# A change to a kernel

A Trainium2 kernel in raw Bass. Each change is traced through the code before it is run; then its result is given, and at the end why.

## The inputs

From the reference program:

~~~python
D_MODEL = 1024
BATCH = 1
SEQ = 512
DEPTH = 1
GRID_W = 64
CTX_LEN = 256
MIX_WIDTH = D_MODEL
POOL_WIDTH = MIX_WIDTH // 2
N_POOL_GROUPS = 4
POOL_GROUP_DIM = POOL_WIDTH // N_POOL_GROUPS
POOL_WINDOWS = (2, 4, 8, 16)
ATTN_WIDTH = MIX_WIDTH - POOL_WIDTH
N_HEADS = 8
HEAD_DIM = ATTN_WIDTH // N_HEADS
NA_KH = 8
NA_KW = 16
NA_QB = 16
NA_KB = 32
NA_NCB = GRID_W // NA_QB
D_FF = 4 * D_MODEL
N_MOD = 6
EPS = 1e-6
N_MEM = 256
MLA_HEADS = 4
QK_NOPE = 128
QK_ROPE = 64
QK_HEAD = QK_NOPE + QK_ROPE
V_HEAD = 128
Q_LORA = 384
KV_LORA = 256
ROPE_THETA = 10000.0
Q_BLOCK = 128
HG_HEADS = 4
HG_DK = 128
HG_DV = 128
HG_CHUNK = 64
MEM_HEADS = 4
MEM_HEAD_DIM = 128
MLA_WIDTH = MLA_HEADS * V_HEAD
HG_KWIDTH = HG_HEADS * HG_DK
HG_WIDTH = HG_HEADS * HG_DV
MEM_WIDTH = MEM_HEADS * MEM_HEAD_DIM
MIX_WIDTH_2 = MLA_WIDTH + HG_WIDTH + MEM_WIDTH
D_FF_2 = -(-8 * D_MODEL // (3 * 256)) * 256
IN_WIDTH = Q_LORA + KV_LORA + QK_ROPE + 2 * HG_KWIDTH + 2 * HG_WIDTH + MEM_WIDTH
def setup_inputs(seed=0):
    out = dict(first_inputs(seed))
    for name, value in second_inputs(seed + 1).items():
        if name != "x":
            out[name + "_2"] = value
    return out
def setup_inputs(seed=0):
    import zlib
    import numpy as np
    out = dict(_drawn_inputs(seed))
    spreads = {}
    factors = {'rpb': 8.0,
     'q_a_norm_2': 3.98,
     'mla_q_norm_2': 4.108,
     'mla_k_norm_2': 4.073,
     'hg_lb_logits_2': 8.0,
     'hg_out_norm_2': 4.307,
     'mem_q_norm_2': 3.57,
     'mla_out_norm_2': 3.622,
     'mem_out_norm_2': 3.83,
     'norm_ffn_2': 2.766}
    for name, (base, spread) in spreads.items():
        noise = np.random.default_rng([zlib.crc32(name.encode()), seed]).standard_normal(out[name].shape)
        drawn = base * np.exp(spread * noise) if base else spread * noise
        out[name] = __import__('jax').numpy.asarray(drawn.astype(out[name].dtype))
    for name, factor in factors.items():
        out[name] = (out[name] * factor).astype(out[name].dtype)
    return out
~~~

## The kernel

This version passes the check below. Parts that the changes do not touch are left out, as marked.

~~~python
import itertools
from collections import namedtuple
import numpy as np
import concourse.bass as bass
from concourse import mybir
F32 = mybir.dt.float32
F32R = mybir.dt.float32r
U8 = mybir.dt.uint8
I32 = mybir.dt.int32
ALU = mybir.AluOpType
ACT = mybir.ActivationFunctionType
AX = mybir.AxisListType.X
# ... lines 13 to 16 left out
NROW = 4
CB = 8
# ... lines 19 to 21 left out
    at = 0
# ... lines 23 to 31 left out
O_ID, O_PERM, O_NA, O_CAUSAL, O_INVF, NCST = 0, 128, 256, 1024, 1152, 1153
WIDE = {"w_in": (12, 16), "w_mem_kv_2": (4, 8), "w_in_2": (14, 18), "w_ukv_2": (4, 8)}
HALF = {"w_mlp_out": 16, "w_down_2": 11, "w_out_2": 4}
def plan_weights():
    plan = []
    def tile(name, m, ks, raw=False):
        plan.extend((name, k, m, raw) for k in ks)
    def wide(name, m0, ks):
# ... lines 40 to 48 stand in the diff
    group([("w_in", m) for m in range(6)], range(8))
    for m in range(6, 12):
        tile("w_in", m, range(8))
    wide("w_in", 12, range(8))
    group([("w_out", m) for m in range(4)], range(8))
# ... lines 54 to 57 left out
    for half in range(2):
# ... lines 59 to 80 left out
    for half in range(2):
# ... lines 82 to 94 left out
def _wide(name, m):
    lo, hi = WIDE.get(name, (0, 0))
    return lo <= m < hi
def _tables():
    place, split, count, final = {}, {}, [], {}
    for at, b in enumerate(PLAN):
# ... lines 101 to 106 left out
    for at, b in enumerate(PLAN):
# ... lines 108 to 114 left out
PLACE, SPLIT, COUNT, RAISED = _tables()
SPLIT_AT = list(SPLIT)
FIRST, PAIRS = 8, 24
ROW_PLACE = [p % NROW if p < 20 else 2 + p % 2 for p in range(PAIRS)]
def row_turn(p):
    return ROW_PLACE[:p + 1].count(ROW_PLACE[p])
# ... lines 121 to 133 left out
        self.engine, self.met = engine, {}
    def wait_ge(self, sem, value):
        if value > self.met.get(sem.name, 0):
            self.engine.wait_ge(sem, value)
            self.met[sem.name] = value
SIGNALS = (
# ... lines 140 to 154 left out
    "lat qp qp_sq qp_g kg k_sq kg_g rope_mm rope qn qn_sq q_n kn kn_sq k_n col col_sb vl_mm vl_a vl_v "
    "mix2_hi mix2 part x2_s x2 ga silu_g gm gu x_out"
).split()
Signals = namedtuple("Signals", SIGNALS)
def before(**stages):
# ... lines 160 to 172 stand in the diff
def rooted(name):
    return 2 * ROOTS.index(name) + 2
def logged(name):
    return 2 * ROOTS.index(name) + 1
def summed(name):
    return SUMMED.index(name) + 1
# ... lines 179 to 194 left out
KS = (0, 64, 192, 256)
def _banks():
    of, n = {}, 0
# ... lines 198 to 208 left out
    for half in range(2):
# ... lines 210 to 220 left out
    for half in range(2):
# ... lines 222 to 225 left out
BANK = _banks()
def build(nc, xt, xn, ctxt, memt, pos, wall, vec, cst, invc, hmask, rpbw, poolw, out):
# ... lines 228 to 230 left out
    row_in = (s.rows0, s.rows1, s.rows2, s.rows3)
    K = 1024
    base = 16512
    def at(name, offset, shape, dt=F32):
        return nc.alloc_sbuf_tensor_at(name, shape, dt, offset=base + offset)
    xT = at("xT", 0, [128, 8, 512])
    hH = at("hH", 16 * K, [128, 8, 512], F32R)
    hL = at("hL", 32 * K, [128, 8, 512], F32R)
# ... lines 239 to 241 left out
    tm = [at("tmp", (88 + 2 * i) * K, [128, 512]) for i in range(4)]
    rs = [at("rs", (96 + 2 * i) * K, [128, 512]) for i in range(2)]
    acc = [at("acc", (100 + 2 * i) * K, [128, 512]) for i in range(2)]
    t0 = 104 * K
    cs = at("cst", t0, [128, NCST])
    vecs = at("vecs", t0 + 4672, [128, NVEC])
    ones = at("ones", t0 + 5312, [128, 128])
    mod = at("mod", t0 + 5824, [128, 48, 2])
    coef = at("coef", t0 + 6208, [128, 5, 8])
# ... lines 251 to 253 left out
    R = t0 + 6656
# ... lines 255 to 258 left out
    hcH = at("hcH", R, [128, 8, 256], F32R)
    hcL = at("hcL", R + 8 * K, [128, 8, 256], F32R)
    vE = at("vE", R + 16 * K, [128, 4, 512])
    xc = vE[:, :, :].rearrange("p a (b t) -> p (a b) t", t=256)
    qT = at("qT", R + 24 * K, [128, 4, 512])
    kT = at("kT", R + 32 * K, [128, 4, 512])
    kcT = at("kcT", R + 40 * K, [128, 4, 256])
    vO = at("vO", R + 44 * K, [128, 3, 512])
    vC = at("vC", R + 50 * K, [128, 2, 512])
    up = at("up", R + 54 * K, [128, 4, 528])
    Q = R + 54 * K + 8448
    xq = at("xq", Q, [128, 8, 512])
# ... lines 271 to 277 stand in the diff
    bra = [at("bra", Q + 2880 * i, [128, 720]) for i in range(2)]
    bms = [at("bms", Q + 5760 + 3 * K * i, [128, 3, 256]) for i in range(2)]
    P1 = [at("P", Q + 11904 + 2 * K * i, [128, 512]) for i in range(3)]
    PT1 = [at("PTs", Q + 18048 + 2 * K * i, [128, 512]) for i in range(2)]
    kvM = at("kvM", R, [128, 4, 512])
# ... lines 283 to 292 left out
    Z = R + 30 * K
# ... lines 294 to 296 left out
    hm = at("hm", Z + 32 * K, [128, 8, 128], U8)
# ... lines 298 to 325 left out
    bank = [nc.alloc_psum_tensor(f"bank{i}", [128, 512], F32)[:, :] for i in range(8)]
    STAT = bank[7]
# ... lines 328 to 330 left out
    def vcs(name):
        p, n = VEC[name]
        return vecs[:, p:p + n]
    def view(ap, off, dims):
        return bass.AP(ap.tensor, ap.offset + off, [list(ap.ap[0])] + dims)
    ident = cs[:, O_ID:O_ID + 128]
    perm = cs[:, O_PERM:O_PERM + 128]
    cc = vcs("cc")
# ... lines 339 to 344 left out
    def turns():
        n = 0
        while True:
# ... lines 348 to 354 stand in the diff
        pe = Queue(nc.tensor)
        matmul, transpose = nc.tensor.matmul, nc.tensor.transpose
        freed = [None] * 8
        def claim(b):
            if freed[b]:
                pe.wait_ge(*freed[b])
            return bank[b]
        def weights(name, k, m, width=1):
# ... lines 363 to 365 left out
            lo, hi = p % CB * 128, (p % CB + width) * 128
# ... lines 367 to 371 left out
        def tile(name, m, ks, outs, part=None):
            for n, k in enumerate(ks):
# ... lines 374 to 376 left out
                for o, x in outs:
                    x_h, x_l, sem, value = x(k)
                    pe.wait_ge(sem, value)
                    mm = products(o, w_h, w_l, x_h, x_l, n == 0, n == len(ks) - 1)
                if raise_:
                    mm.then_inc(s.product, 1)
        def group(tiles, ks, x, outs, beside=None):
            for n, k in enumerate(ks):
                x_h, x_l, sem, value = x(k)
                pe.wait_ge(sem, value)
                for (name, m), o in zip(tiles, outs):
                    w_h, w_l, raise_ = weights(name, k, m)
                    mm = products(o, w_h, w_l, x_h, x_l, n == 0, n == len(ks) - 1)
                    if raise_:
                        mm.then_inc(s.product, 1)
                    if beside is not None:
                        beside(k, m)
        def rows(name, m0, ks, tokens, outs, beside=None):
            for n, k in enumerate(ks):
                w_h, w_l, raise_ = weights(name, k, m0, 4)
                for x, o in zip(tokens, outs):
                    x_h, x_l, sem, value = x(k)
                    pe.wait_ge(sem, value)
                    matmul(o, x_h, w_h, start=n == 0, stop=False)
                    matmul(o, x_h, w_l, start=False, stop=False)
                    mm = matmul(o, x_l, w_h, start=False, stop=n == len(ks) - 1)
                if raise_:
                    mm.then_inc(s.product, 1)
                if beside is not None:
                    beside(k)
        def statistic(name, parts, n=512):
            o = claim(7)
            for i, (sq, lo, hi) in enumerate(parts):
                mm = matmul(o[:, 0:n], ones[lo:hi, :], sq, start=i == 0, stop=i == len(parts) - 1)
            mm.then_inc(s.summed, 1)
            freed[7] = s.root, logged(name)
        def scores(a, i, parts):
            o = claim(a.sc(i))
            for lhsT, rhs, c0, c1, first, last in parts:
                mm = matmul(o[:, c0:c1], lhsT, rhs, start=first, stop=last)
            mm.then_inc(s.scores, 1)
            freed[a.sc(i)] = s.expd, a.base + i + 1
        def turn(a, i):
            o = claim(a.pt(i))
            pe.wait_ge(s.scaled, a.base + i + 1)
            for c in range(0, a.w(i), 128):
                mm = transpose(o[:, c:c + 128], a.P[i % 3][:, c:c + 128], ident)
            mm.then_inc(s.turned, 1)
            freed[a.pt(i)] = s.turned_sb, a.base + i + 1
        def weigh(a, i, o, values):
            pe.wait_ge(s.turned_sb, a.base + i + 1)
# ... lines 428 to 452 stand in the diff
            for j in range(8):
                mm = matmul(o[:, j:j + 1], macc[sec % 2][:, 128 * j:128 * j + 128], ones[:, 0:1], start=True, stop=True)
# ... lines 455 to 485 stand in the diff
            if m >= 6:
                tile("w_in", m, range(8), [(claim(BANK["w_in", m]), X1)])
            freed[BANK["w_in", m]] = s.q, m - 3
        for m in range(8, 12):
            b, b2, b3 = BANK["w_in", m], BANK["ctx", m], BANK["pool", m - 8]
            tile("w_in", m, range(8), [(claim(b), X1), (claim(b2)[:, 0:256], XC)])
# ... lines 492 to 498 left out
            freed[b3] = s.pool_y, g + 1
        late_columns(2)
# ... lines 501 to 510 stand in the diff
            pe.wait_ge(s.q, h // 2 + 1)
            pe.wait_ge(s.k, 2 * (h // 2) + 2)
            q_ = qT[r0:r0 + 64, h // 2, 128 * nb:128 * nb + 128]
            scores(near, i, [(q_, kT[r0:r0 + 64, h // 2, ks:ks + 256], 0, 256, True, True),
                             (q_, kcT[r0:r0 + 64, h // 2, :], 256, 512, True, True)])
        def near_values(i):
            h, nb = divmod(i, 4)
            r0, ks, b = 64 * (h % 2), KS[nb], near.o(i)
            if i % 8 == 0:
# ... lines 520 to 534 stand in the diff
            if 0 <= i - 3 < near.n:
                near_values(i - 3)
            if i in (4, 9):
                late_columns(3 if i == 4 else 4)
        def MX(k):
            return hH[:, k, :], hL[:, k, :], s.mix, MIXED[k]
        group([("w_out", m) for m in range(4)], range(8), MX, [claim(BANK["w_out", m]) for m in range(4)])
        for m in range(4):
            freed[BANK["w_out", m]] = s.y_sq, m + 1
        for m in range(4, 8):
# ... lines 545 to 548 left out
            if m == 5:
                pe.wait_ge(s.add_v, ADD_V.m + 7)
# ... lines 551 to 561 left out
        outs = [claim(BANK["mem_v", i]) for i in range(2)]
# ... lines 563 to 567 left out
        freed[7] = s.root, logged("pre_mlp")
# ... lines 569 to 572 left out
        for half in range(2):
# ... lines 574 to 596 left out
        group(fs, range(8), X3, [claim(BANK[t]) for t in fs])
# ... lines 598 to 827 left out
        for half in range(2):
# ... lines 829 to 848 left out
    def scalar_program():
# ... lines 850 to 852 left out
        held = [None] * 4
        def ahead(name, k, m, chunks=NHL):
            nonlocal split_n
            while split_n < reach(name, k, m, chunks):
                i = split_n
                c = SPLIT_AT[i]
                n = sum(b is not None for b in PLAN[c * CB:c * CB + CB]) * 128
                act.wait_ge(raw_in[i % NRAW], 16 * (i // NRAW + 1))
                if i >= NHL:
                    act.wait_ge(s.product, chunk_done(i - NHL))
                activation(wH[i % NHL][:, 0:n], raw[i % NRAW][:, 0:n], ACT.Copy).then_inc(s.w_hi, 1)
                split_n += 1
        def room(t):
            if held[t]:
                act.wait_ge(*held[t])
        def copy(dst, src, sem, scale=None):
            if scale is None:
                activation(dst, src, ACT.Copy).then_inc(sem, 1)
            else:
                activation(dst, src, ACT.Copy, scale=scale).then_inc(sem, 1)
        def root(name, features, dst, n=512, from_=None):
            if from_ is None:
                act.wait_ge(s.summed, summed(name))
            else:
                act.wait_ge(*from_)
            activation(dst[:, 0:n], STAT[:, 0:n], ACT.Ln, bias=eps[:, 0:1], scale=1.0 / features).then_inc(s.root, 1)
            act.wait_ge(s.root, logged(name))
            activation(dst[:, 0:n], dst[:, 0:n], ACT.Exp, scale=-0.5).then_inc(s.root, 1)
        def square(dst, src, sem):
            activation(dst, src, ACT.Square).then_inc(sem, 1)
        def exponent(a, i):
            g, w = a.base + i, a.w(i)
            act.wait_ge(s.top, g + 1)
            act.wait_ge(s.turned, max(a.base, g - 2))
            activation(a.P[i % 3][:, 0:w], bank[a.sc(i)][:, 0:w], ACT.Exp, bias=small[i % 6][:, 0:1], scale=a.scale,
                       accum_out=small[i % 6][:, 1:2]).then_inc(s.expd, 1)
        def turned(a, i):
            g, w = a.base + i, a.w(i)
            act.wait_ge(s.turned, g + 1)
            act.wait_ge(s.weighed, max(a.base, g - 1))
# ... lines 893 to 942 stand in the diff
                ahead("w_in", 7, m)
            act.wait_ge(s.product, done("w_in", 7, m))
            if m < 4:
                activation(up[:, m, 8:520].rearrange("p (r c) -> p c r", c=64),
                           bank[BANK["w_in", m]].rearrange("p (c r) -> p c r", r=8), ACT.Copy).then_inc(s.u, 1)
            elif m < 8:
                copy(qT[:, m - 4, :], bank[BANK["w_in", m]], s.q, 0.125)
            else:
                copy(kT[:, m - 8, :], bank[BANK["w_in", m]], s.k)
                copy(kcT[:, m - 8, :], bank[BANK["ctx", m]][:, 0:256], s.k)
# ... lines 953 to 977 stand in the diff
            n = i // 8
            act.wait_ge(s.weighed, i + 1)
            act.wait_ge(s.mix, max(0, MIXED[4 + n - 1]) if n else 0)
            activation(tm[0][:, :].rearrange("p (r c) -> p c r", c=64),
# ... lines 982 to 990 stand in the diff
            if 0 <= i - 3 < near.n:
                near_out(i - 3)
            if i % 4 == 1 and i < 16:
                g = i // 4
                act.wait_ge(s.pool_y, g + 1)
                copy(hH[:, g, :], up[:, g, 0:512], s.hi)
            if i in (10, 18, 26):
                ahead("w_out", (i - 10) // 4, 0, 1)
        def mixer_tile(m):
# ... lines 1000 to 1003 left out
            if m == 0:
                act.wait_ge(s.summed, summed("x"))
# ... lines 1006 to 1071 left out
        for half in range(2):
# ... lines 1073 to 1372 left out
        for half in range(2):
# ... lines 1374 to 1387 left out
    def vector_program():
        dve = Queue(nc.vector)
        tt, ts, stt = nc.vector.tensor_tensor, nc.vector.tensor_scalar, nc.vector.scalar_tensor_tensor
        late_n = 0
        def rest(low, src, high, sem):
            tt(low, src, high.bitcast(F32), ALU.subtract).then_inc(sem, 1)
        def late_rows(n):
            nonlocal late_n
            for _ in range(n):
                (sec, k), pair = divmod(late_n, 8), FIRST + late_n // 2
                place = ROW_PLACE[pair]
# ... lines 1399 to 1402 left out
                if k == 0:
                    dve.wait_ge(s.mod_sum, max(0, sec - 1))
                    ts(sums, w, ck, None, ALU.mult).then_inc(s.mod_acc, 1)
                else:
                    dve.wait_ge(s.mod_acc, late_n)
                    stt(out=sums, in0=w, scalar=ck, in1=sums, op0=ALU.mult, op1=ALU.add).then_inc(s.mod_acc, 1)
                late_n += 1
        def late_vector(sec):
            dve.wait_ge(s.mod_sum, sec - 1)
            tt(mod[:, 8 * sec:8 * sec + 8, 0], STAT[:, 0:8], vcs("b_mod")[:, 8 * sec:8 * sec + 8],
               ALU.add).then_inc(s.mod_late, 1)
        def top(a, i):
            g, w = a.base + i, a.w(i)
            b, sm = bank[a.sc(i)], small[i % 6]
            nc.vector.tensor_reduce(sm[:, 0:1], b[:, 0:w], AX, ALU.max, negate=True).then_inc(
                s.biased if a.scale != 1.0 else s.top, 1)
        def normalize(a, i):
# ... lines 1420 to 1422 left out
            dve.wait_ge(s.recip, g + 1)
            ts(a.P[i % 3][:, 0:w], a.P[i % 3][:, 0:w], sm[:, 2:3], None, ALU.mult).then_inc(s.scaled, 1)
# ... lines 1425 to 1480 stand in the diff
            src, length, step, i = up[:, g, :], 528, 1, 0
            dve.wait_ge(s.u, g + 1)
            dve.wait_ge(s.pad, 2)
            while step < w:
                o = pa[i % 2][:, 0:length - step]
                dve.wait_ge(s.pooled, n)
                tt(o, src[:, 0:length - step], src[:, step:length], ALU.add).then_inc(s.pooled, 1)
                src, length, step, i, n = pa[i % 2], length - step, 2 * step, i + 1, n + 1
            lo = w // 2
            dve.wait_ge(s.pooled, n)
            dve.wait_ge(s.pool_in, 32)
# ... lines 1492 to 1518 stand in the diff
        window(2)
        late_rows(4)
        window(3)
# ... lines 1522 to 1541 stand in the diff
                late_vector(3 if i == 6 else 4)
        late_rows(8)
        dve.wait_ge(s.mod_late, 3)
        tt(coef[:, 2, :], mod[:, 16:24, 0], vcs("g_post_mix"), ALU.mult).then_inc(s.coef_b, 1)
        stt(out=coef[:, 3, :], in0=mod[:, 32:40, 0], scalar=1.0, in1=vcs("g_pre_mlp"), op0=ALU.add,
            op1=ALU.mult).then_inc(s.coef_b, 1)
        for j in range(1, 8):
            dve.wait_ge(s.m_sq, j + 1)
            if j > 1:
                dve.wait_ge(s.add_v, ADD_V.m + j - 1)
            tt(acc[1][:, 0:256], acc[1][:, 0:256], tm[2 + j % 2][:, 0:256], ALU.add).then_inc(s.add_v, 1)
        late_vector(5)
        dve.wait_ge(s.root, rooted("mem"))
        dve.wait_ge(s.mix, 8)
        for j in range(9):
            if j < 8:
                if j >= 2:
                    dve.wait_ge(s.rest_g if j % 2 else s.rest_v, REST.hm + j // 2)
                stt(out=tm[j % 2][:, 0:256], in0=xm[:, j, :], scalar=vc("norm_mem_2", j), in1=rs[0][:, 0:256],
                    op0=ALU.mult, op1=ALU.mult).then_inc(s.full, 1)
# ... lines 1562 to 1618 left out
        for half in range(2):
# ... lines 1620 to 1907 left out
        for half in range(2):
# ... lines 1909 to 1922 left out
            for m in range(8):
                dve.wait_ge(s.product, done("w_down_2", 11 * half + 10, m))
                tt(xT[:, m, :], xT[:, m, :], bank[BANK["w_down_2", 8 * half + m]], ALU.add).then_inc(s.x_out, 1)
    def gpsimd_program():
        pool = Queue(nc.gpsimd)
        tt = nc.gpsimd.tensor_tensor
        split_n = 0
        def ahead(name, k, m, chunks=NHL):
            nonlocal split_n
            while split_n < reach(name, k, m, chunks):
                i = split_n
                c = SPLIT_AT[i]
                n = sum(b is not None for b in PLAN[c * CB:c * CB + CB]) * 128
                pool.wait_ge(s.w_hi, i + 1)
                tt(wL[i % NHL][:, 0:n], raw[i % NRAW][:, 0:n], wH[i % NHL][:, 0:n].bitcast(F32),
                   ALU.subtract).then_inc(s.w_lo, 1)
                split_n += 1
        def rest(low, src, high, sem):
            tt(low, src, high.bitcast(F32), ALU.subtract).then_inc(sem, 1)
# ... lines 1942 to 1977 stand in the diff
            pool.wait_ge(bias_in[h % 2], 16 * (h // 2 + 1))
            pool.wait_ge(s.cst_in, 16)
            if h >= 2:
                pool.wait_ge(s.biased, 4 * (h - 1))
            for n, j0 in enumerate((16, 8, 0)):
                src = bra[h % 2][:, :].rearrange("p (j f) -> p j f", f=15)[:, 16 - j0:48 - j0, 0:8][:, ::-1, ::-1]
                tt(bms[h % 2][:, n, :].rearrange("p (j f) -> p j f", f=8), src,
                   cs[:, O_NA + 256 * n:O_NA + 256 * n + 256].rearrange("p (j f) -> p j f", f=8),
                   ALU.add).then_inc(s.bias, 1)
# ... lines 1987 to 1990 left out
        for i in range(near.n + 3):
            if i % 8 == 2 and i > 2:
                n = i // 8 - 1
                pool.wait_ge(s.hi, HI.mix + MIXED[4 + n])
# ... lines 1995 to 2023 left out
        for half in range(2):
# ... lines 2025 to 2153 left out
        for half in range(2):
# ... lines 2155 to 2165 left out
    def sync_program():
        sp = Queue(nc.sync)
        def bias_load(h):
            if h >= 2:
                sp.wait_ge(s.bias, 3 * (h - 1))
            nc.sync.dma_start(bra[h % 2][:, :], rpbw[h]).then_inc(bias_in[h % 2], 16)
        def rows_load(*pairs):
# ... lines 2173 to 2179 stand in the diff
                                  ).then_inc(row_in[ROW_PLACE[p]], 16)
        def weights_load(i):
            if i >= NRAW:
                sp.wait_ge(s.w_lo, i - NRAW + 1)
# ... lines 2184 to 2198 stand in the diff
                bias_load(1)
            if i == first_out + 2:
                sp.wait_ge(s.v_a, 2)
                sp.wait_ge(s.v_v, 2)
                for n in range(3):
                    for h in range(2):
                        nc.sync.dma_start(vO[64 * h:64 * h + 64, n, :],
                                          vE[64 - 64 * h:128 - 64 * h, n + h, :]).then_inc(s.vo_in, 16)
                bias_load(2)
                bias_load(3)
            if i == first_out + NRAW:
                for h in range(4, 8):
                    bias_load(h)
                sp.wait_ge(s.mod_acc, 24)
                nc.sync.dma_start(xT[:, :, :], xn).then_inc(s.xn_in, 16)
            if i == first_out + NRAW + NHL:
                sp.wait_ge(s.weighed, 32)
                rows_load(20, 21, 22, 23)
            if i == first_f + NRAW:
                sp.wait_ge(s.lo, LO.b + 32)
                for n in range(2):
                    nc.sync.dma_start(tm[n][:, :], hmask[:, 4 * n:4 * n + 4, :].rearrange("p l t -> p (l t)")
                                      ).then_inc(row_in[n], 16)
# ... lines 2222 to 2237 left out
def _constants():
    cst = np.zeros((128, NCST), np.float32)
# ... lines 2240 to 2244 left out
    for n, (nb, c0) in enumerate(((0, 0), (1, 8), (3, 32))):
# ... lines 2246 to 2282 left out
    mats.update(w_in_2=w2, w_uq_2=uq, w_ukv_2=ukv)
# ... lines 2284 to 2305 left out
    cst, invc, hmask = _constants()
# ... lines 2307 to 2324 left out
~~~

## The check

Each version is built for the chip and then run in the instruction-level simulator with its race detector on. The run must end, and the outputs must be finite and agree with the reference within bounds. A version can fail by a data race, a semaphore race, a deadlock, NaN or inf, wrong values, a read of memory that it has not written, or a refusal by the build. The simulator fills memory that was never written with NaN and refuses most reads of bytes that still belong to an earlier tile.

## Change 1, to the kernel above

~~~diff
--- before.py
+++ after.py
@@ -40,9 +40,9 @@
         plan.extend((name, k, m0 + j, False) for k in ks for j in range(4))
     def group(tiles, ks):
         plan.extend((name, k, m, False) for k in ks for name, m in tiles)
-    for half in range(2):
+    for quarter in range(4):
         for k in range(8):
-            plan.extend(("w_mod", k, 8 * sec + 4 * half + j, True) for sec in range(2) for j in range(4))
+            plan.extend(("w_mod", k, 8 * sec + 2 * quarter + j, True) for sec in range(2) for j in range(2))
     for sec in range(2, 6):
         for k in range(8):
             plan.extend(("w_mod", k, 8 * sec + j, True) for j in range(8))
@@ -160,13 +160,16 @@
     n = [0, *itertools.accumulate(stages.values())]
     return namedtuple("Before", stages)(*n[:-1])
 SQ = before(x=8, c=8, xt=8, f=8, h3=8, lat=5, om=4, x2=12)
-ADD_V = before(x=3, c=7, m=7, h3=7)
-ADD_G = before(x=3, y=7, f=7, lat=3, om=3, x2=10)
-HI = before(h1=8, hc=8, mix=8, hm=8, h2=8, b=32, h3=8, lat=5, ml=4, h4=8, fb=22)
+ADD_V = before(c=7, m=7, h3=7)
+ADD_G = before(y=7, f=7, lat=3, om=3, x2=10)
+HI = before(first=16, mix=8, hm=8, h2=8, b=32, h3=8, lat=5, ml=4, h4=8, fb=22)
 MULT = before(hc=8, h2=8)
-FULL = before(h1=8, hc=8, hm=8, h2=8)
-REST = before(h1=4, hc=4, hm=4, h2=4)
+FULL = before(first=16, hm=8, h2=8)
+REST = before(first=8, hm=4, h2=4)
 LO = before(b=32, h3=8, lat=5, ml=4, h4=8, fb=22)
+NORMS = [("x", 0), ("x", 2), ("x", 4), ("ctx", 0), ("ctx", 2), ("x", 6), ("ctx", 4), ("ctx", 6)]
+def normed(which, j):
+    return NORMS.index((which, j - j % 2))
 ROOTS = ("x ctx mem mix pre_mlp mk0 mk1 mk2 mk3 post_mlp h3 mq0 mq1 mq2 mq3 hg0 hg1 hg2 hg3 lq lk q0 q1 q2 q3 "
          "k0 k1 k2 k3 om ol ffn").split()
 SUMMED = [n for n in ROOTS if n != "pre_mlp"]
@@ -271,7 +274,8 @@
     rows_ = [at("rows", at_, [128, 2, CB * 128]) for at_ in (0, 8 * K, Q + 18176, R + 46 * K)]
     mrow = [at("mrow", R + (24 + 2 * i) * K, [128, 512]) for i in range(2)]
     cond = at("cond", R + 28 * K, [128, 8, 32])
-    sel = at("sel", R + 29 * K, [128, 4])
+    sel = at("sel", R + 29 * K, [128, 3, 2])
+    xsq = at("xsq", R, [128, 8, 512])
     pa = [at("pa", Q + 2112 * i, [128, 528]) for i in range(2)]
     icn = at("icn", Q + 4224, [128, 4, 512])
     pw = at("pw", Q + 4224 + 8 * K, [128, 4, 128])
@@ -348,7 +352,7 @@
             yield n % 4
             n += 1
     NA = namedtuple("NA", "n base w sc pt o P PT scale")
-    near = NA(32, 0, lambda i: 512, lambda i: 4 + i % 3, lambda i: 2 + i % 2, lambda i: i // 8 % 2, P1, PT1, 1.0)
+    near = NA(32, 0, lambda i: 512, lambda i: 4 + (i + 2) % 3, lambda i: 2 + i % 2, lambda i: i // 8 % 2, P1, PT1, 1.0)
     memory = NA(16, MEM0, lambda i: 256, lambda i: i % 2, lambda i: 2, lambda i: 3, P2, PT2, 128.0 ** -0.5)
     latent = NA(16, LAT0, lambda i: 128 * (i % 4 + 1), lambda i: (0, 1, 6)[i % 3], lambda i: 2, lambda i: 3, P3, PT3, 192.0 ** -0.5)
     def tensor_program():
@@ -428,25 +432,25 @@
             for n, v in enumerate(values):
                 mm = matmul(o, v, a.PT[i % 2][:, 128 * n:128 * n + 128], start=n == 0, stop=n == len(values) - 1)
             mm.then_inc(s.weighed, 1)
-        def first_rows(n):
-            half, k = divmod(n, 8)
-            p = ROW_PLACE[n // 2]
-            pe.wait_ge(row_in[p], 16 * row_turn(n // 2))
+        def first_rows(p):
+            quarter, half = divmod(p, 2)
+            place = ROW_PLACE[p]
+            pe.wait_ge(row_in[place], 16 * row_turn(p))
             pe.wait_ge(s.silu_c, 1)
-            pe.wait_ge(s.mod_row, half)
-            for i in range(2):
-                g = 32 * (2 * i + k % 2)
-                mm = matmul(bank[6][g:g + 32, :], cond[:, k, :], rows_[p][:, n % 2, 512 * i:512 * i + 512],
-                            start=k < 2, stop=k >= 6)
+            pe.wait_ge(s.mod_row, quarter)
+            for i in range(4):
+                mm = matmul(bank[6][32 * i:32 * i + 32, :], cond[:, 4 * half + i, :],
+                            rows_[place][:, i // 2, 512 * (i % 2):512 * (i % 2) + 512], start=half == 0, stop=half == 1)
             mm.then_inc(s.mod_mm, 1)
-        def first_columns(half):
+        def first_columns(quarter):
             o = claim(7)
             pe.wait_ge(s.sel, 3)
-            pe.wait_ge(s.mod_row, half + 1)
+            pe.wait_ge(s.mod_row, quarter + 1)
             for j in range(4):
-                mm = matmul(o[:, 4 * j:4 * j + 4], mrow[half][:, 128 * j:128 * j + 128], sel[:, :], start=True, stop=True)
+                mm = matmul(o[:, 2 * j:2 * j + 2], mrow[quarter % 2][:, 128 * j:128 * j + 128], sel[:, 2, :], start=True,
+                            stop=True)
             mm.then_inc(s.mod_col, 1)
-            freed[7] = s.mod_ab, 2 * half + 2
+            freed[7] = s.mod_ab, quarter + 1
         def late_columns(sec):
             o = claim(7)
             pe.wait_ge(s.mod_acc, 8 * (sec - 1))
@@ -455,31 +459,31 @@
             mm.then_inc(s.mod_sum, 1)
             freed[7] = s.mod_late, sec - 1
         pe.wait_ge(s.ones, 3)
-        for n in range(4):
-            first_rows(n)
-        pe.wait_ge(s.add_g, ADD_G.x + 3)
-        pe.wait_ge(s.add_v, ADD_V.x + 3)
-        statistic("x", [(acc[0][:, :], 0, 128), (acc[1][:, :], 0, 128)])
-        for n in range(4, 8):
-            first_rows(n)
+        o = claim(7)
+        for j in range(8):
+            pe.wait_ge(s.sq, SQ.x + j + 1)
+            mm = matmul(o, ones[:, :], xsq[:, j, :], start=j == 0, stop=j == 7)
+        mm.then_inc(s.summed, 1)
+        freed[7] = s.root, logged("x")
+        first_rows(0)
+        first_rows(1)
         first_columns(0)
-        freed[6] = s.mod_row, 2
+        freed[6] = s.mod_row, 4
         def X1(k):
-            return hH[:, k, :], hL[:, k, :], s.rest_g if k % 2 else s.rest_v, REST.h1 + k // 2 + 1
+            return hH[:, k, :], hL[:, k, :], s.rest_g if k % 2 else s.rest_v, REST.first + normed("x", k) + 1
         def XC(k):
-            return hcH[:, k, :], hcL[:, k, :], s.rest_g if k % 2 else s.rest_v, REST.hc + k // 2 + 1
-        def second_half(k, m):
-            if (k, m) in ((0, 5), (1, 2), (1, 5), (2, 2)):
-                n = 8 + 2 * ((0, 5), (1, 2), (1, 5), (2, 2)).index((k, m))
-                first_rows(n)
-                first_rows(n + 1)
-            if (k, m) == (3, 0):
-                first_columns(1)
-            if (k, m) == (6, 5):
+            return hcH[:, k, :], hcL[:, k, :], s.rest_g if k % 2 else s.rest_v, REST.first + normed("ctx", k) + 1
+        def other_quarters(k, m):
+            if k in (0, 2, 4) and m == 3:
+                first_rows(k + 2)
+                first_rows(k + 3)
+            if k in (0, 2, 4) and m == 5:
+                first_columns(k // 2 + 1)
+            if (k, m) == (3, 3):
                 pe.wait_ge(s.add_v, ADD_V.c + 7)
                 statistic("ctx", [(acc[1][:, 0:256], 0, 128)], 256)
         first = [("w_in", m) for m in range(6)]
-        group(first, range(8), X1, [claim(BANK[t]) for t in first], second_half)
+        group(first, range(8), X1, [claim(BANK[t]) for t in first], other_quarters)
         for m in range(4):
             freed[BANK["w_in", m]] = s.u, m + 1
         for m in range(4, 8):
@@ -501,10 +505,14 @@
         def tokens(h_h, h_l, x, n):
             return [lambda k, i=i: (h_h[:, k, 128 * i:128 * i + 128], h_l[:, k, 128 * i:128 * i + 128], *x(k)[2:])
                     for i in range(n)]
-        outs = [claim(i) for i in range(6)]
-        rows("w_in", 12, range(8), tokens(hH, hL, X1, 4) + tokens(hcH, hcL, XC, 2), outs)
-        for i in range(6):
-            freed[i] = (s.v_a if i % 2 else s.v_v), i // 2 + 1
+        def first_scores(k):
+            if k == 6:
+                near_scores(0)
+        def value_rows_of_first():
+            outs = [claim(i) for i in range(6)]
+            rows("w_in", 12, range(8), tokens(hH, hL, X1, 4) + tokens(hcH, hcL, XC, 2), outs, first_scores)
+            for i in range(6):
+                freed[i] = (s.v_a if i % 2 else s.v_v), (2, 2, 3, 3, 1, 1)[i]
         def near_scores(i):
             h, nb = divmod(i, 4)
             r0, ks = 64 * (h % 2), KS[nb]
@@ -520,15 +528,17 @@
                 claim(b)
             pe.wait_ge(s.v_a, 3)
             pe.wait_ge(s.v_v, 3)
-            pe.wait_ge(s.vo_in, 96)
+            if ks % 128:
+                pe.wait_ge(s.vo_in, 96)
             local = [(vE, ks // 128 + n) if ks % 128 == 0 else (vO, (ks - 64) // 128 + n) for n in range(2)]
             v_ = [a[:, n, 64 * h:64 * h + 64] for a, n in local]
             v_ += [vC[:, n, 64 * h:64 * h + 64] for n in range(2)]
             weigh(near, i, bank[b][r0:r0 + 64, 128 * nb:128 * nb + 128], v_)
             if i % 8 == 7:
                 freed[b] = s.attended, i // 8 + 1
+        value_rows_of_first()
         for i in range(near.n + 3):
-            if i < near.n:
+            if 0 < i < near.n:
                 near_scores(i)
             if 0 <= i - 2 < near.n:
                 turn(near, i - 2)
@@ -893,50 +903,55 @@
             copy(a.PT[i % 2][:, 0:w], bank[a.pt(i)][:, 0:w], s.turned_sb)
         nc.scalar.dma_start(vecs[:, :], vec).then_inc(s.vec_in, 16)
         nc.scalar.dma_start(cs[:, 0:O_NA], cst[:, 0:O_NA]).then_inc(s.ident_in, 16)
-        act.wait_ge(s.ones, 3)
-        act.wait_ge(s.vec_in, 16)
-        activation(cond[:, :, 0:2], cc.rearrange("p (k c) -> p k c", c=2), ACT.Silu).then_inc(s.silu_c, 1)
-        activation(cc, cc, ACT.Silu).then_inc(s.silu_c, 1)
-        nc.scalar.preload_act_table_set("natural_log_exp_and_others")
+        nc.scalar.preload_act_table_set("silu_and_others")
         for j in range(8):
             act.wait_ge(s.xq1_in if j >= 4 else s.xq0_in, 16)
-            if j < 2:
-                square(acc[j][:, :], xq[:, j, :], s.sq)
-            else:
-                t = 2 + j % 2
-                room(t)
-                square(tm[t][:, :], xq[:, j, :], s.sq)
-                held[t] = (s.add_v, ADD_V.x + j // 2) if j % 2 else (s.add_g, ADD_G.x + j // 2)
+            square(xsq[:, j, :], xq[:, j, :], s.sq)
+            if j == 3:
+                act.wait_ge(s.ones, 3)
+                act.wait_ge(s.vec_in, 16)
+                activation(cond[:, :, 0:2], cc.rearrange("p (k c) -> p k c", c=2), ACT.Silu).then_inc(s.silu_c, 1)
+                activation(cc, cc, ACT.Silu).then_inc(s.silu_c, 1)
+        nc.scalar.preload_act_table_set("natural_log_exp_and_others")
         root("x", 1024, rs[0])
         def first_norm(j):
-            act.wait_ge(s.coef_a, 2 * (j // 4) + 2)
+            act.wait_ge(s.coef_a, j // 2 + 1)
             act.wait_ge(s.x_scaled, j + 1)
             activation(hH[:, j, :], xq[:, j, :], ACT.Identity, bias=mod[:, j, 0:1],
                        scale=coef[:, 0, j:j + 1]).then_inc(s.hi, 1)
+        def context_high(j):
+            act.wait_ge(s.mult, MULT.hc + j + 1)
+            activation(hcH[:, j, :], tm[j % 2][:, 0:256], ACT.Identity, bias=mod[:, j, 1:2],
+                       scale=coef[:, 1, j:j + 1]).then_inc(s.hi, 1)
         ahead("w_in", 0, 0, 1)
         first_norm(0)
         first_norm(1)
         ahead("w_in", 0, 0, 2)
         first_norm(2)
         first_norm(3)
-        nc.scalar.dma_start(xc, ctxt).then_inc(s.ctx_in, 16)
-        nc.scalar.dma_start(cs[:, O_NA:], cst[:, O_NA:]).then_inc(s.cst_in, 16)
         ahead("w_in", 0, 0, 3)
-        ahead("w_in", 4, 0, 1)
-        ahead("w_in", 4, 0, 2)
-        for j in range(4, 8):
-            first_norm(j)
-        ahead("w_in", 4, 0, 3)
+        act.wait_ge(s.ctx_in, 16)
         for j in range(8):
-            act.wait_ge(s.ctx_in, 16)
             if j == 0:
-                act.wait_ge(s.summed, summed("x"))
                 square(acc[1][:, 0:256], xc[:, 0, :], s.sq)
             else:
                 t = 2 + j % 2
                 room(t)
                 square(tm[t][:, 0:256], xc[:, j, :], s.sq)
                 held[t] = s.add_v, ADD_V.c + j
+        nc.scalar.dma_start(cs[:, O_NA:], cst[:, O_NA:]).then_inc(s.cst_in, 16)
+        ahead("w_in", 4, 0, 1)
+        first_norm(4)
+        first_norm(5)
+        ahead("w_in", 4, 0, 2)
+        root("ctx", 1024, rs[1], 256)
+        for j in range(4):
+            context_high(j)
+        first_norm(6)
+        first_norm(7)
+        ahead("w_in", 4, 0, 3)
+        for j in range(4, 8):
+            context_high(j)
         ahead("w_in", 7, 6, 1)
         def projected(m):
             if m >= 6:
@@ -953,25 +968,18 @@
                 g = m - 8
                 act.wait_ge(s.pool_mm, g + 1)
                 copy(up[:, g, 0:512], bank[BANK["pool", g]], s.pool_y, vc("pool_scale", g))
-        root("ctx", 1024, rs[1], 256)
         act.wait_ge(s.pad, 2)
-        for j in range(8):
-            act.wait_ge(s.mult, MULT.hc + j + 1)
-            activation(hcH[:, j, :], tm[j % 2][:, 0:256], ACT.Identity, bias=mod[:, j, 1:2],
-                       scale=coef[:, 1, j:j + 1]).then_inc(s.hi, 1)
-            if j == 3:
-                ahead("w_in", 7, 6, 2)
-                projected(0)
-                projected(1)
-        for m in range(2, 12):
+        for m in range(12):
             projected(m)
         for k in range(8):
             ahead("w_in", k, 12)
+        act.wait_ge(s.rest_g, REST.first + 8)
+        exponent(near, 0)
         act.wait_ge(s.product, done("w_in", 7, 15))
+        act.wait_ge(s.mod_acc, 24)
+        copy(vC[:, 1, :], bank[5], s.v_a)
         copy(vE[:, 1, :], bank[1], s.v_a)
         copy(vE[:, 3, :], bank[3], s.v_a)
-        act.wait_ge(s.mod_acc, 24)
-        copy(vC[:, 1, :], bank[5], s.v_a)
         def near_out(i):
             if i % 8 < 7:
                 return
@@ -982,9 +990,8 @@
                        bank[near.o(i)].rearrange("p (c r) -> p c r", r=8), ACT.Copy).then_inc(s.attended, 1)
             act.wait_ge(s.attended, n + 1)
             copy(hH[:, 4 + n, :], tm[0][:, :], s.hi)
-        act.wait_ge(s.rest_g, REST.hc + 4)
         for i in range(near.n + 3):
-            if i < near.n:
+            if 0 < i < near.n:
                 exponent(near, i)
             if 0 <= i - 2 < near.n:
                 turned(near, i - 2)
@@ -1425,56 +1432,84 @@
         nc.vector.memset(ones[:, :], 1.0).then_inc(s.ones, 1)
         nc.vector.memset(eps[:, :], EPS).then_inc(s.ones, 1)
         nc.vector.memset(cond[:, :, :], 0.0).then_inc(s.ones, 1)
-        for j in (3, 5, 7):
-            dve.wait_ge(s.sq, SQ.x + j + 1)
-            dve.wait_ge(s.add_v, ADD_V.x + j // 2 - 1)
-            tt(acc[1][:, :], acc[1][:, :], tm[3][:, :], ALU.add).then_inc(s.add_v, 1)
         dve.wait_ge(s.ident_in, 16)
-        nc.vector.memset(sel[:, :], 0.0).then_inc(s.sel, 1)
-        dve.wait_ge(s.sel, 1)
         for i in range(2):
-            g = slice(64 * i, 64 * i + 64)
-            tt(sel[g, 2 * i:2 * i + 2], ident[g, 64 * i:64 * i + 2], ident[g, 64 * i + 32:64 * i + 34],
-               ALU.add).then_inc(s.sel, 1)
+            tt(sel[:, i, :], ident[:, 64 * i:64 * i + 2], ident[:, 64 * i + 32:64 * i + 34], ALU.add).then_inc(s.sel, 1)
+        dve.wait_ge(s.sel, 2)
+        tt(sel[:, 2, :], sel[:, 0, :], sel[:, 1, :], ALU.add).then_inc(s.sel, 1)
         dve.wait_ge(s.vec_in, 16)
-        def first_vectors(half):
-            dve.wait_ge(s.mod_mm, 8 * half + 8)
-            nc.vector.tensor_copy(mrow[half][:, :], bank[6]).then_inc(s.mod_row, 1)
-        def first_coefficients(half):
-            f0 = 4 * half
-            dve.wait_ge(s.mod_col, half + 1)
-            for sec in range(2):
-                tt(mod[:, 8 * sec + f0:8 * sec + f0 + 4, :],
-                   STAT[:, 0:16].rearrange("p (j s c) -> p j s c", s=2, c=2)[:, :, sec, :],
-                   view(vcs("b_mod"), 8 * sec + f0, [[1, 4], [0, 2]]), ALU.add).then_inc(s.mod_ab, 1)
-            dve.wait_ge(s.mod_ab, 2 * half + 2)
-            for c in range(2):
-                stt(out=coef[:, c, f0:f0 + 4], in0=mod[:, 8 + f0:12 + f0, c], scalar=1.0,
-                    in1=vcs("g_pre_mix")[:, f0:f0 + 4], op0=ALU.add, op1=ALU.mult).then_inc(s.coef_a, 1)
-        def first_norm(half):
-            dve.wait_ge(s.coef_a, 2 * half + 2)
-            for j in range(4 * half, 4 * half + 4):
-                dve.wait_ge(s.x_scaled, j + 1)
-                if j >= 2:
-                    dve.wait_ge(s.rest_g if j % 2 else s.rest_v, REST.h1 + j // 2)
-                t = tm[j % 2][:, :]
-                ts(t, xq[:, j, :], coef[:, 0, j:j + 1], mod[:, j, 0:1], ALU.mult, ALU.add).then_inc(s.full, 1)
-                if j % 2 == 0:
-                    dve.wait_ge(s.hi, HI.h1 + j + 1)
-                    dve.wait_ge(s.full, FULL.h1 + j + 1)
-                    rest(hL[:, j, :], t, hH[:, j, :], s.rest_v)
+        def first_vectors(quarter):
+            dve.wait_ge(s.mod_mm, 2 * quarter + 2)
+            dve.wait_ge(s.mod_col, max(0, quarter - 1))
+            nc.vector.tensor_copy(mrow[quarter % 2][:, :], bank[6]).then_inc(s.mod_row, 1)
+        def first_coefficients(quarter):
+            f0 = 2 * quarter
+            dve.wait_ge(s.mod_col, quarter + 1)
+            tt(view(mod[:, f0, :], 0, [[16, 2], [2, 2], [1, 2]]),
+               STAT[:, 0:8].rearrange("p (s j c) -> p s j c", j=2, c=2),
+               view(vcs("b_mod"), f0, [[8, 2], [1, 2], [0, 2]]), ALU.add).then_inc(s.mod_ab, 1)
+            dve.wait_ge(s.mod_ab, quarter + 1)
+            stt(out=view(coef[:, 0, f0:f0 + 2], 0, [[8, 2], [1, 2]]),
+                in0=view(mod[:, 8 + f0, :], 0, [[1, 2], [2, 2]]), scalar=1.0,
+                in1=view(vcs("g_pre_mix"), f0, [[0, 2], [1, 2]]), op0=ALU.add, op1=ALU.mult).then_inc(s.coef_a, 1)
+        def scaled(j):
+            tt(xq[:, j, :], xq[:, j, :], rs[0][:, :], ALU.mult).then_inc(s.x_scaled, 1)
+        def first_norm(quarter):
+            n = normed("x", 2 * quarter)
+            dve.wait_ge(s.coef_a, quarter + 1)
+            dve.wait_ge(s.x_scaled, 2 * quarter + 2)
+            for i in range(2):
+                j = 2 * quarter + i
+                dve.wait_ge(s.rest_g if i else s.rest_v, REST.first + n)
+                ts(tm[i][:, :], xq[:, j, :], coef[:, 0, j:j + 1], mod[:, j, 0:1], ALU.mult, ALU.add).then_inc(s.full, 1)
+                if i == 0:
+                    dve.wait_ge(s.hi, HI.first + 2 * n + 1)
+                    dve.wait_ge(s.full, FULL.first + 2 * n + 1)
+                    rest(hL[:, j, :], tm[0][:, :], hH[:, j, :], s.rest_v)
+        def context_norm(j0):
+            n = normed("ctx", j0)
+            dve.wait_ge(s.root, rooted("ctx"))
+            for i in range(2):
+                dve.wait_ge(s.rest_g if i else s.rest_v, REST.first + n)
+                tt(tm[i][:, 0:256], xc[:, j0 + i, :], rs[1][:, 0:256], ALU.mult).then_inc(s.mult, 1)
+            for i in range(2):
+                j, t = j0 + i, tm[i][:, 0:256]
+                dve.wait_ge(s.hi, HI.first + 2 * n + i + 1)
+                dve.wait_ge(s.mult, MULT.hc + j + 1)
+                ts(t, t, coef[:, 1, j:j + 1], mod[:, j, 1:2], ALU.mult, ALU.add).then_inc(s.full, 1)
+                if i == 0:
+                    dve.wait_ge(s.full, FULL.first + 2 * n + 1)
+                    rest(hcL[:, j, :], t, hcH[:, j, :], s.rest_v)
         dve.wait_ge(s.root, rooted("x"))
-        for half in range(2):
-            for j in range(4 * half, 4 * half + 4):
-                tt(xq[:, j, :], xq[:, j, :], rs[0][:, :], ALU.mult).then_inc(s.x_scaled, 1)
-            first_vectors(half)
-            first_coefficients(half)
-            first_norm(half)
+        scaled(0)
+        scaled(1)
+        first_vectors(0)
+        first_coefficients(0)
+        first_norm(0)
+        scaled(2)
+        scaled(3)
+        first_vectors(1)
+        first_coefficients(1)
+        first_norm(1)
         for j in range(1, 8):
             dve.wait_ge(s.sq, SQ.c + j + 1)
             if j > 1:
                 dve.wait_ge(s.add_v, ADD_V.c + j - 1)
             tt(acc[1][:, 0:256], acc[1][:, 0:256], tm[2 + j % 2][:, 0:256], ALU.add).then_inc(s.add_v, 1)
+        scaled(4)
+        scaled(5)
+        first_vectors(2)
+        first_coefficients(2)
+        first_norm(2)
+        context_norm(0)
+        context_norm(2)
+        scaled(6)
+        scaled(7)
+        first_vectors(3)
+        first_coefficients(3)
+        first_norm(3)
+        context_norm(4)
+        context_norm(6)
         def window(g):
             w = (2, 4, 8, 16)[g]
             n = POOL_STEPS[g - 1] if g else 0
@@ -1492,27 +1527,6 @@
             tt(icn[:, g, :], src[:, 8 - lo:520 - lo], icn[:, g, :], ALU.mult).then_inc(s.pooled, 1)
             dve.wait_ge(s.pooled, n + 1)
             tt(icn[:, g, :], icn[:, g, :], up[:, g, 8:520], ALU.subtract).then_inc(s.pooled, 1)
-        def context_norm(j0):
-            def scale(j):
-                dve.wait_ge(s.root, rooted("ctx"))
-                if j >= 2:
-                    dve.wait_ge(s.rest_g if j % 2 else s.rest_v, REST.hc + j // 2)
-                tt(tm[j % 2][:, 0:256], xc[:, j, :], rs[1][:, 0:256], ALU.mult).then_inc(s.mult, 1)
-            def shift(j):
-                t = tm[j % 2][:, 0:256]
-                dve.wait_ge(s.hi, HI.hc + j + 1)
-                dve.wait_ge(s.mult, MULT.hc + j + 1)
-                ts(t, t, coef[:, 1, j:j + 1], mod[:, j, 1:2], ALU.mult, ALU.add).then_inc(s.full, 1)
-                if j % 2 == 0:
-                    dve.wait_ge(s.full, FULL.hc + j + 1)
-                    rest(hcL[:, j, :], t, hcH[:, j, :], s.rest_v)
-            scale(j0)
-            scale(j0 + 1)
-            shift(j0)
-            shift(j0 + 1)
-        dve.wait_ge(s.rest_g, REST.h1 + 4)
-        for j in range(0, 8, 2):
-            context_norm(j)
         window(0)
         window(1)
         late_rows(4)
@@ -1522,20 +1536,23 @@
         late_rows(8)
         late_vector(2)
         late_rows(8)
+        def near_top(i):
+            h, nb = divmod(i, 4)
+            o = bank[near.sc(i)][:, 0:256]
+            dve.wait_ge(s.scores, i + 1)
+            dve.wait_ge(s.bias, 3 * h + 3)
+            tt(o, o, bms[h % 2][:, (0, 1, 1, 2)[nb], :], ALU.add).then_inc(s.biased, 1)
+            dve.wait_ge(s.biased, i + 1)
+            top(near, i)
+        near_top(0)
         dve.wait_ge(s.product, done("w_in", 7, 15))
+        dve.wait_ge(s.mod_acc, 24)
+        nc.vector.tensor_copy(vC[:, 0, :], bank[4]).then_inc(s.v_v, 1)
         nc.vector.tensor_copy(vE[:, 0, :], bank[0]).then_inc(s.v_v, 1)
         nc.vector.tensor_copy(vE[:, 2, :], bank[2]).then_inc(s.v_v, 1)
-        dve.wait_ge(s.mod_acc, 24)
-        nc.vector.tensor_copy(vC[:, 0, :], bank[4]).then_inc(s.v_v, 1)
         for i in range(near.n + 3):
-            if i < near.n:
-                h, nb = divmod(i, 4)
-                o = bank[near.sc(i)][:, 0:256]
-                dve.wait_ge(s.scores, i + 1)
-                dve.wait_ge(s.bias, 3 * h + 3)
-                tt(o, o, bms[h % 2][:, (0, 1, 1, 2)[nb], :], ALU.add).then_inc(s.biased, 1)
-                dve.wait_ge(s.biased, i + 1)
-                top(near, i)
+            if 0 < i < near.n:
+                near_top(i)
             if 0 <= i - 1 < near.n:
                 normalize(near, i - 1)
             if i in (6, 11):
@@ -1942,36 +1959,34 @@
         def add_squares(sums, j, there, first):
             pool.wait_ge(there, first + j + 1)
             tt(sums, sums, tm[2 + j % 2][:, :], ALU.add).then_inc(s.add_g, 1)
-        for j in (2, 4, 6):
-            if j > 2:
-                pool.wait_ge(s.add_g, ADD_G.x + j // 2 - 1)
-            add_squares(acc[0][:, :], j, s.sq, SQ.x)
-        def first_norm(j):
-            pool.wait_ge(s.full, FULL.h1 + j + 1)
-            pool.wait_ge(s.hi, HI.h1 + j + 1)
-            rest(hL[:, j, :], tm[1][:, :], hH[:, j, :], s.rest_g)
+        def first_rest(which, j):
+            low, high = (hL[:, j, :], hH[:, j, :]) if which == "x" else (hcL[:, j, :], hcH[:, j, :])
+            n = normed(which, j)
+            pool.wait_ge(s.full, FULL.first + 2 * n + 2)
+            pool.wait_ge(s.hi, HI.first + 2 * n + 2)
+            rest(low, tm[1][:, 0:512 if which == "x" else 256], high, s.rest_g)
         ahead("w_in", 0, 0, 1)
-        first_norm(1)
+        first_rest("x", 1)
         ahead("w_in", 0, 0, 2)
-        first_norm(3)
+        first_rest("x", 3)
         ahead("w_in", 0, 0, 3)
         ahead("w_in", 4, 0, 1)
+        first_rest("x", 5)
         ahead("w_in", 4, 0, 2)
-        first_norm(5)
-        first_norm(7)
+        first_rest("ctx", 1)
+        first_rest("ctx", 3)
+        first_rest("x", 7)
         ahead("w_in", 4, 0, 3)
-        pool.wait_ge(s.hi, HI.h1 + 8)
-        pool.wait_ge(s.full, FULL.h1 + 8)
+        n = normed("x", 6)
+        pool.wait_ge(s.hi, HI.first + 2 * n + 2)
+        pool.wait_ge(s.full, FULL.first + 2 * n + 2)
         nc.gpsimd.dma_start(pw[:, :, :], poolw).then_inc(s.pool_in, 16)
         nc.gpsimd.dma_start(icn[:, :, :], invc.partition_broadcast(128)).then_inc(s.pool_in, 16)
         nc.gpsimd.memset(up[:, :, 0:8], 0.0).then_inc(s.pad, 1)
         nc.gpsimd.memset(up[:, :, 520:528], 0.0).then_inc(s.pad, 1)
+        first_rest("ctx", 5)
+        first_rest("ctx", 7)
         ahead("w_in", 7, 6, 1)
-        for j in (1, 3, 5, 7):
-            if j == 5:
-                ahead("w_in", 7, 6, 2)
-            pool.wait_ge(s.full, FULL.hc + j + 1)
-            rest(hcL[:, j, :], tm[1][:, 0:256], hcH[:, j, :], s.rest_g)
         for m in range(6, 12):
             ahead("w_in", 7, m)
         def bias(h):
@@ -2173,7 +2188,7 @@
             for p in pairs:
                 q = row_ahead(p)
                 if q is not None and q < FIRST:
-                    sp.wait_ge(s.mod_mm, 2 * q + 2)
+                    sp.wait_ge(s.mod_mm, q + 1)
                 elif q is not None:
                     sp.wait_ge(s.mod_acc, 2 * (q - FIRST) + 2)
                 nc.sync.dma_start(rows_[ROW_PLACE[p]][:, :, :], wall[2 * p:2 * p + 2].rearrange("c p n -> p c n")
@@ -2184,15 +2199,19 @@
             nc.sync.dma_start(raw[i % NRAW][:, :], wall[SPLIT_AT[i]]).then_inc(raw_in[i % NRAW], 16)
         nc.sync.dma_start(xq[:, 0:4, :], xt[:, 0:4, :]).then_inc(s.xq0_in, 16)
         nc.sync.dma_start(xq[:, 4:8, :], xt[:, 4:8, :]).then_inc(s.xq1_in, 16)
-        rows_load(0, 1, 2, 3)
+        rows_load(0, 1)
         weights_load(0)
         weights_load(1)
+        rows_load(2, 3)
+        weights_load(2)
+        nc.sync.dma_start(xc, ctxt).then_inc(s.ctx_in, 16)
         rows_load(4, 5)
-        weights_load(2)
+        weights_load(3)
+        weights_load(4)
         rows_load(6, 7)
         first_v, first_out = number("w_in", 0, 12), number("w_out", 0, 0)
         first_f = number("w_in_2", 0, 10)
-        for i in range(3, len(SPLIT)):
+        for i in range(5, len(SPLIT)):
             if i == first_v + NRAW:
                 sp.wait_ge(s.pool_mm, 4)
                 bias_load(0)
~~~

### Trace

1. Hunks in order.
   - The `w_mod` plan goes from halves to quarters.
   - Tables `HI`, `FULL`, `REST` are merged, `ADD_V` and `ADD_G` lose their x stage, and `NORMS`/`normed` are added.
   - `sel` becomes [128,3,2], and `xsq` appears at R.
   - `near.sc` rotates to 4+(i+2)%3.
   - PE: `first_rows`, `first_columns`, the x statistic and `other_quarters` change. `near_scores(0)` moves inside the value rows, `freed[0..5]` gets new counts, and the `vo_in` wait becomes conditional.
   - ACT: squares go to `xsq`, norms are reordered, `exponent(near, 0)` is early, and the `vC` copy comes before the `vE` copies.
   - DVE: `sel`, quarter coefficients, interleaved norms, `near_top(0)` early, and `vC` before `vE`.
   - Pool: rests reordered.
   - SP: row waits use `q + 1`, the context load moves here, and the first loads are reordered.

2. Does the new plan order match `first_rows`? One quarter and one k give sec 0 j 0,1 then sec 1 j 0,1, which is 4 blocks or 512 columns. A chunk of 8 blocks holds two k, and a pair holds four. `rows_[place][:, i // 2, 512 * (i % 2):...]` with `cond[:, 4 * half + i, :]` picks k = 4*half+i. Pair 0 covers k 0..3 and pair 1 covers k 4..7, with start on half 0 and stop on half 1. The four row groups 32i are different quadrants of bank 6, so each start clears only its own bits, as the Trainium skill's PSUM page states. The layout agrees.

3. Do the columns sum correctly? `sel[:,0]` holds ident columns 0,1 plus 32,33. `sel[:,1]` holds 64,65 plus 96,97. Index 2 adds them after `s.sel` 2, and PE waits for 3. The product over 128 partitions gives the four-group sum for c 0,1. STAT 0:8 is (s j c), and the `mod` view steps 16, 2, 1 are section, tile, c. The `coef` output [8,2],[1,2] meets in0 [1,2],[2,2]: c, then f. Values close.

4. `mrow` has two slots. Quarter 2 writes slot 0 after `mod_col` 1, and quarter 3 writes slot 1 after `mod_col` 2. Bank 6 is rewritten for quarter q after `mod_row` q. STAT reuse goes through `freed[7] = s.mod_ab, quarter + 1`. Ordered.

5. `xsq` spans R to R+16K, the bytes of `hcH` and `hcL`. First writer: ACT squares. Reader: the x statistic, one wait per j. `context_high` comes after `root("ctx")`, whose `summed` increment follows the x statistic in PE order, and matmuls complete in program order. No overlap with `xc` at R+16K. The context squares use `acc[1]` and tm[2..3], no longer touched by the x squares.

6. Does the interleaving deadlock? PE at k=2 needs pair n=1, so quarter 1, whose columns are issued at (0,5). k=4 needs quarter 2, issued at (2,5). The context statistic at (3,3) needs seven additions, which DVE performs before `scaled(4)`. k=6 needs n=5, behind `context_norm(0)` and `(2)`, which need root ctx from (3,3). Quarter 3 comes from (4,5), before k=6. No cycle on printed lines.

7. Do the merged counts match? ACT raises `hi` as x0..5, c0..3, x6,7, c4..7, which is `NORMS` with two per entry. DVE `full` has the same order. `rest_v` and `rest_g` rise once per entry, with Pool order x1,x3,x5,c1,c3,x7,c5,c7. For x6, n=5: `hi` must reach 11, and ten earlier highs plus x6 make 11. Closed.

8. Early near scores: i=0 uses bank 6, PE waits `q` 1 and `k` 2, and the claim precedes the write. i=1 takes bank 4 and i=2 bank 5, freed at `v_v` 1 and `v_a` 1, the new `vC` copies. i=3 takes bank 6 again after `expd` 1. Banks 0 to 3 carry counts 2,2,3,3, matching copies `vE` 0 and 1, then 2 and 3. On PE the reordering is followed everywhere. `P1` at Q+11904 overlaps old `icn` and `pw`. The near bias depends on `bias_load(0)`, which SP issues after `pool_mm` 4, and `exponent` needs `top` from that bias. Closed.

9. Who else waits on `v_a` and `v_v`? SP does, in lines the diff leaves alone: at `i == first_out + 2`, `sp.wait_ge(s.v_a, 2)` and `sp.wait_ge(s.v_v, 2)`, then DMAs from `vE[64 - 64 * h:128 - 64 * h, n + h, :]`. Over n 0..2 and h 0..1, n+h takes 0 to 3, so all four blocks are read. Before the change, ACT raised `v_a` as vE1 = 1, vE3 = 2, vC1 = 3, and DVE raised `v_v` as vE0 = 1, vE2 = 2, vC0 = 3. Value 2 covered every `vE` block. Now ACT gives vC1 = 1, vE1 = 2, vE3 = 3, and DVE gives vC0 = 1, vE0 = 2, vE2 = 3. Value 2 leaves vE2 and vE3 uncovered.

10. Does something else order SP behind the third copies? SP's preceding `weights_load(first_out + 1)` waits for `w_lo` first_out+2-NRAW, which concerns chunks before `w_out`. ACT's matching highs come from `ahead` calls up to `ahead("w_in", 7, m)` in `projected`, issued before the copies. Pool's low parts depend on those highs. `bias_load(0)` and `bias_load(1)` wait only for `pool_mm` or nothing. The value of NRAW is left out, but any positive one leaves that chunk before first_out+2. None of these is raised by copy three.

11. Could timing hide it? With counts at 2, the third ACT copy `vE[:, 3, :]` and third DVE copy `vE[:, 2, :]` have just been allowed to start. The DMA with n=2, h=1 reads `vE[0:64, 3, :]`, and n=1, h=1 and n=2, h=0 read block 2. No semaphore relates these accesses, so the detector has an unordered write and read on every schedule. PE's later waits for 3 protect PE's own accesses, not these DMAs. Should the DMA run early, `vO` would also carry old context bytes.

12. The conditional `vo_in` wait: KS 64 and 192 use `vO` and still wait for 96, while 0 and 256 take their local values only from `vE`. The `vO` destination overlaps `rows_[3]` from R+46K. Both copy queues take `mod_acc` 24 before their first copy, so the late row reads are over before the DMA.

13. Weighing: quarters, counts and bank claims hold on the printed lines. The one fault is SP's stale threshold of 2, met in the first attention block before any output exists. The forecast is a data race on `vE` between the third copies and the `vO` DMAs.

Verdict before the run: it fails with a data race (chance of passing: 4 in 100).

### Result

The version failed with a data race.

~~~text
RaceCondition: Single-core race (core 0)
READ(vE_91) without proper synchronization with prior op WRITE(vE_91) which is DVE instruction #113, but this READ is only synchronized with DVE instructions through #112. The current op is SDMA packets on HWDGE queue of SP (qSPDynamicHW) engines 0,1,2,3,4,5,6,7,8,9,10,11,12,13,14,15 (#46 on engine 0).
Prior Instruction I-9563 : DVE TensorCopy out=[dt.float32@vE_91_set+1024:[[2048, 128], [1, 512]]] in=[dt.float32@bank2_set:[[512, 128], [1, 512]]]  update:S[s_v_v]++1
Current Instruction I-263 :  SP DMACopy out=[dt.float32@vO_95_set+98816:[[1536, 64], [1, 512]]] in=[dt.float32@vE_91_set+1024:[[2048, 64], [1, 512]]] queue=qSPDynamicHW mode=Copy oob_is_err=True cce_op=AluOpType.bypass single_packet=False ant_dge_precooked=False  update:S[s_vo_in]+=16
~~~

## Trying a fix

Step 9 found it. The WRITE is the DVE `tensor_copy` of `bank2` into `vE[:, 2, :]` (offset 1024), now the third `v_v` increment; the READ is SP's `vO` DMA, covered only through #112, the second. Both thresholds of 2 must become 3, since `vE[:, 3, :]` has the same gap through `v_a`.

~~~diff
--- before.py
+++ after.py
@@ -2218,6 +2218,6 @@
                 bias_load(1)
             if i == first_out + 2:
-                sp.wait_ge(s.v_a, 2)
-                sp.wait_ge(s.v_v, 2)
+                sp.wait_ge(s.v_a, 3)
+                sp.wait_ge(s.v_v, 3)
                 for n in range(3):
                     for h in range(2):
~~~

With 3 on both semaphores every `vE` block is written before any `vO` DMA. The third copies wait for nothing that SP issues after this point: `near_values` takes `vo_in` only later on PE, and the late rows are already loaded. The counts match those PE waits for. The risk left is a second fault that the race hid, in the reordered norms, the early scores or the `mod_sum` waits on left-out lines. Chance of passing: 80 in 100.

The patched version passed the check.

The run confirms that waiting for 3 on both `s.v_a` and `s.v_v` closes the race; it was not run on a chip. Each 3 was not tested alone. The patch cures the fault and gives up no part of the change. The first three `vO` DMAs read only blocks 0 and 1, so they do not need the third copies; one pair of waits stands before all six, as it did before the change. The forecast's "the late rows are already loaded" is too wide: `rows_load(20, 21, 22, 23)` comes later. `mod_acc` 24 needs only pairs 8 to 19. Their loads are left out, but the failing run had them: its `vO` DMA was ordered after the second `v_v` copy, which DVE makes only after `mod_acc` 24.

## Why change 1 failed

A wait on a counting semaphore must reach the increment of the last write it guards. Before the change, the order `vE`, `vE`, `vC` on each engine protected these SP lines. A chip is exposed too: the Trainium skill's overview page says that engines synchronize only through semaphores, so `vO` could take old `xc` bytes. That was not run.

The trace in hindsight. Step 9 decided it by recounting both sequences, and step 11 named the message's read on block 2 at n=1, h=1.

Step 10 rested partly on a left-out line: its phrase "chunks before `w_out`" holds only for NRAW of 2 or more. With 1 the awaited chunk would be `first_out`, and whether ACT makes its high part before its copies rests on `reach` and `NHL`, which are also left out. The message settles it for the DVE copy of block 2.

Step 12 is too wide where it says that the late row reads are over before the DMA. `mod_acc` 24 covers pairs 8 to 19 only; pairs 20 to 23 are loaded and read later. That does no harm to `vO`, since their loads wait for `s.weighed` 32, when PE has finished the near attention that reads it.

Step 6 on deadlock, step 7 on merged counts and step 8 on bank claims are borne out in the simulator by the patched version, which differs from the failing one only in the two thresholds. No second fault showed.

To carry over. When a change reorders instructions that increment one counting semaphore, recount every wait on it, including those on another queue in lines the diff leaves alone, against the write each value now stands for.
